# A change to a kernel

A Trainium2 kernel in raw Bass. Each change is traced through the code before it is run; then its result is given, and at the end why.

## The inputs

From the reference program:

~~~python
D_MODEL = 1024
BATCH = 1
SEQ = 256
DEPTH = 2
CTX_LEN = 256
GRID_W = 64
D_MIX = D_MODEL
DIFF_HEADS = 4
DIFF_HEAD_DIM = 32
DIFF_V_DIM = 2 * DIFF_HEAD_DIM
DIFF_WIDTH = DIFF_HEADS * DIFF_V_DIM
HGRN_HEADS = 4
HGRN_K = 128
HGRN_V = 128
HGRN_WIDTH = HGRN_HEADS * HGRN_V
HGRN_CHUNK = 32
SWA_Q_HEADS = 4
SWA_KV_HEADS = 2
SWA_GROUP = SWA_Q_HEADS // SWA_KV_HEADS
SWA_HEAD_DIM = 64
SWA_WIDTH = SWA_Q_HEADS * SWA_HEAD_DIM
WINDOW = 128
Q_BLOCK = 128
D_FF = 2816
N_EXPERTS = 8
TOP_K = 2
ROPE_BASE = 10000.0
NORM_EPS = 1e-6
IN_SIZES = (DIFF_WIDTH,) * 3 + (HGRN_WIDTH,) * 5 + (SWA_WIDTH, SWA_KV_HEADS * SWA_HEAD_DIM, SWA_KV_HEADS * SWA_HEAD_DIM)
D_IN = sum(IN_SIZES)
N_DENSE = (DEPTH + 1) // 2
N_MOE = DEPTH // 2
F32 = jnp.float32
kernel_name = 'hymba_style_diffusion_hybrid_trunk'
_drawn_inputs = setup_inputs
def setup_inputs(seed: int = 0) -> dict:
    key = jax.random.key(seed)
    ks = jax.random.split(key, 24)
    nrm = lambda k, shape, s: jax.random.normal(k, shape, F32) * s
    gain = lambda k, shape: 1.0 + 0.02 * jax.random.normal(k, shape, F32)
    return {
        'x': nrm(ks[0], (BATCH, SEQ, D_MODEL), 1.0),
        'c': nrm(ks[1], (BATCH, D_MODEL), 1.0),
        'ctx': nrm(ks[2], (BATCH, CTX_LEN, D_MODEL), 1.0),
        'c_ctx': nrm(ks[3], (D_MODEL,), 1.0),
        'ada_w': nrm(ks[4], (DEPTH, D_MODEL, 6 * D_MODEL), 0.5 * D_MODEL ** -0.5),
        'ada_b': nrm(ks[5], (DEPTH, 6 * D_MODEL), 0.02),
        'norm_mix_g': gain(ks[6], (DEPTH, D_MODEL)),
        'norm_ffn_g': gain(ks[7], (DEPTH, D_MODEL)),
        'w_in': nrm(ks[8], (DEPTH, D_MODEL, D_IN), D_MODEL ** -0.5),
        'w_out': nrm(ks[9], (DEPTH, D_MIX, D_MODEL), D_MIX ** -0.5),
        'diff_qk_norm_g': gain(ks[10], (DEPTH, 2, DIFF_HEAD_DIM)),
        'diff_lambda': nrm(ks[11], (DEPTH, 4, DIFF_HEAD_DIM), 0.1),
        'diff_subln_g': gain(ks[12], (DEPTH, DIFF_V_DIM)),
        'hgrn_lb_logits': nrm(ks[13], (2, DEPTH, HGRN_WIDTH), 0.5),
        'hgrn_norm_g': gain(ks[14], (DEPTH, HGRN_V)),
        'swa_qk_norm_g': gain(ks[15], (DEPTH, 2, SWA_HEAD_DIM)),
        'swa_sink': nrm(ks[16], (DEPTH, SWA_Q_HEADS), 0.5),
        'ffn_w1': nrm(ks[17], (N_DENSE, D_MODEL, D_FF), D_MODEL ** -0.5),
        'ffn_w3': nrm(ks[18], (N_DENSE, D_MODEL, D_FF), D_MODEL ** -0.5),
        'ffn_w2': nrm(ks[19], (N_DENSE, D_FF, D_MODEL), D_FF ** -0.5),
        'moe_router': nrm(ks[20], (N_MOE, D_MODEL, N_EXPERTS), D_MODEL ** -0.5),
        'moe_w1': nrm(ks[21], (N_MOE, N_EXPERTS, D_MODEL, D_FF), D_MODEL ** -0.5),
        'moe_w3': nrm(ks[22], (N_MOE, N_EXPERTS, D_MODEL, D_FF), D_MODEL ** -0.5),
        'moe_w2': nrm(ks[23], (N_MOE, N_EXPERTS, D_FF, D_MODEL), D_FF ** -0.5),
    }
def setup_inputs(seed=0):
    import zlib
    import numpy as np
    out = dict(_drawn_inputs(seed))
    spreads = {}
    factors = {'norm_mix_g': 6.389,
     'norm_ffn_g': 3.872,
     'diff_qk_norm_g': 8.0,
     'diff_lambda': 2.712,
     'diff_subln_g': 50.52,
     'hgrn_lb_logits': 8.0,
     'hgrn_norm_g': 6.904,
     'swa_qk_norm_g': 8.0,
     'swa_sink': 8.0}
    for name, (base, spread) in spreads.items():
        noise = np.random.default_rng([zlib.crc32(name.encode()), seed]).standard_normal(out[name].shape)
        drawn = base * np.exp(spread * noise) if base else spread * noise
        out[name] = jnp.asarray(drawn.astype(out[name].dtype))
    for name, factor in factors.items():
        out[name] = (out[name] * factor).astype(out[name].dtype)
    return out
~~~

## The kernel

This version passes the check below. Parts that the changes do not touch are left out, as marked.

~~~python
from contextlib import ExitStack
import math
import numpy as np
import concourse.bass as bass
import concourse.mybir as mybir
F32 = mybir.dt.float32
U8 = mybir.dt.uint8
BF16 = mybir.dt.bfloat16
I32 = mybir.dt.int32
ALU = mybir.AluOpType
ACT = mybir.ActivationFunctionType
AX = mybir.AxisListType
P = 128
D = 1024
KC = D // P
NT = 4
# ... lines 17 to 19 left out
D_FF = 2816
FC = D_FF // P
# ... lines 22 to 25 left out
NH = 4
C_AQK, C_AV, C_BQ, C_BI, C_BFF, C_BFB, C_BG, C_C = 0, 512, 768, 1280, 1792, 2304, 2816, 3328
LEVELS = [1, 2, 4, 8, 16, 32, 64]
FT = [(0, 512), (512, 512), (1024, 512), (1536, 512), (2048, 512), (2560, 256)]
# ... lines 30 to 32 left out
K_AT = {k: sum(K_WIDTH[j] for j in range(k)) for k in K_WIDTH}
# ... lines 34 to 82 left out
def trunk(nc, t):
    ctx = ExitStack()
    with ctx:
# ... lines 86 to 88 left out
        def S(name):
            if name not in sems:
                sems[name] = ctx.enter_context(nc.semaphore(name))
            return sems[name]
        X = sb("X", [P, NT, D])
# ... lines 94 to 114 left out
        STAT = sb("STAT", [P, 3, 96])
        PS = ctx.enter_context(nc.psum_tensor("PS", [P, 8, 512], F32))
        def B(i):
            return PS[:, i, :]
# ... lines 119 to 121 left out
        def A(at, *shape):
            n = int(np.prod(shape))
            a = int(at * 256)
            v = ARENA[:, a:a + n]
            names = "abcde"[:len(shape)]
            if len(shape) == 1:
                return v
            return v.rearrange(f"p ({' '.join(names)}) -> p {' '.join(names)}", **dict(zip(names[1:], shape[1:])))
# ... lines 130 to 144 left out
        XN = A(24, NT, D)
        HT = A(0, KC, 512)
        TMP = A(108, NT, 512)
        TMP2 = A(116, NT, 512)
        QKT = A(108, 4, 512)
        CT = A(116, 3, 512)
        AST = A(122, 6, 32, 2)
        EX = A(24, 4, 2, 512)
# ... lines 153 to 158 stand in the diff
        YT = A(24, 2, 512)
        ADAB = [A(124, 512), A(101, 512)]
        MROW = [A(126, 512), A(103, 512)]
        def parts(at, kib, *shape):
            v = ARENA[:, 256 * at:256 * (at + kib)].bitcast(BF16).rearrange(
                "p (h a b) -> p h a b", h=2, b=shape[-1])
            return v[:, 0], v[:, 1]
        ACTH, ACTL = parts(16, 44, FC, 512)
        HTH, HTL = parts(113, 16, KC, 512)
        MTH, MTL = parts(0, 16, KC, 512)
        WSPLIT = [parts(61 + 16 * i, 16, KC, 512) for i in range(2)]
        HSPLIT = [parts(145 + 8 * i, 8, KC // 2, 512) for i in range(2)]
        UT = A(93, 4, 512)
        FTMP = A(61, 8, 512)
        in_layer0 = {
# ... lines 174 to 178 left out
            "o_added": 2 * NT, "out_mm": 2 * NT}
# ... lines 180 to 183 left out
        for step in ("s", "mx", "nb", "exp", "r", "ratio", "p", "pt", "at", "pv", "o"):
            in_layer0["a_" + step] = 2 * NH * NT
        def since(L, name):
            return L * in_layer0[name]
# ... lines 188 to 195 left out
        def rows_of(v):
            return v.rearrange("p k n -> p (k n)").rearrange("p (c n) -> p c n", n=D)
        def item(key, place, pieces, used, split=False, part=lambda v: v):
            loads[place] += 16 * len(pieces)
            it = dict(place=place, full=loads[place], raw=part(RAW_AT[place]),
                      place_free=sorted({free[b] for b in BLOCKS[place] if b in free}),
                      loads=[(ada_view(RAW_AT[place]) if where == "ada" else
# ... lines 203 to 207 left out
            if split:
                kind = "H" if place[0] == "H" else "W"
                users = slot_users[kind]
                hi, lo = (HSPLIT if kind == "H" else WSPLIT)[len(users) % 2]
                it["number"] = len(slot_users["H"]) + len(slot_users["W"]) + 1
                it["hi"], it["lo"] = part(hi), part(lo)
# ... lines 214 to 228 left out
                    ("bi", "N", C_BI, 512, "act"), ("bg", "N", C_BG, 512, "act")):
                for u in (lat if key == "bg" else range(4)):
                    out.append((key, u, kind, c0, w, eng))
            return out
        def ada_view(v):
            return v.rearrange("p k n -> p (k n)").rearrange("p (k n) -> p k n", n=2048)
        def ada_item(L, j, place):
# ... lines 236 to 250 stand in the diff
                    ada_item(0, j, ("R0", "R1", "E0", "E1")[j])
            units = proj_units(L)
            for g, key in enumerate(dict.fromkeys(u[0] for u in units)):
                c0, w = next((u[3], u[4]) for u in units if u[0] == key)
                last = max(i for i, u in enumerate(units) if u[0] == key)
                if key == "c":
                    pieces = [(slice(64 * n, 64 * n + 64), cols(t["w_in"][L], C_C + 64 * h, 64))
                              for n, h in enumerate((0, 2, 1, 3))]
                    pieces.append((slice(256, 512), cols(t["w_in"][L], C_C + 256, 256)))
                else:
                    pieces = [(slice(0, w), cols(t["w_in"][L], c0, w))]
                item((key, L), f"R{g % 2}", pieces, ("proj_mm", since(L, "proj_mm") + last + 1))
                if L == 0:
                    for j in {1: (4, 5, 6, 7), 2: (8, 9), 3: (10, 11)}.get(g, ()):
                        ada_item(0, j, ("E2", "E1")[j % 2])
            n_out = NT if L == 0 else 2
            for h in range(2):
                for half in range(2):
                    item(("out", L, h, half), f"H{half}",
                         [(slice(0, 512), cols(t["w_out"][L], 512 * h, 512)[:, 4 * half:4 * half + 4, :])],
                         ("out_half", 2 * L + h + 1) if half == 0 else ("out_mm", since(L, "out_mm") + n_out * (h + 1)),
                         split=True)
            if L == 0:
                for key in FFN_LOADS:
                    n = key[-1]
                    place = {"w1": "R0", "w3": "R0", "ada": "R1", "w2": f"R{n % 2}"}[key[0]]
                    if key[0] == "ada":
                        ada_item(1, n, place)
                    elif key[0] == "w2":
                        rows = min(4 * P, D_FF - 4 * P * n)
                        src = t["ffn_w2"][0][4 * P * n:4 * P * n + rows, :].rearrange("(c p) n -> p c n", p=P)
                        item(key, place, [(None, src)], ("ffn_y_mm", n + 1), split=True,
                             part=lambda v, r=rows // P: v[:, 0:2 * r, :])
                    else:
                        f0, w = FT[n]
                        item(key, place, [(slice(0, w), cols(t["ffn_" + key[0]][0], f0, w))],
                             ("ffn_u_mm" if key[0] == "w1" else "ffn_v_mm", 4 * n + w // P),
# ... lines 288 to 292 left out
        def act_split(act, key):
# ... lines 294 to 296 left out
            act.activation(it["hi"], raw, ACT.Copy).then_inc(S("split_hi"), 1)
        def dve_split(dve, key):
            it = items[key]
            dve.wait_ge(S("split_hi"), it["number"])
            dve.tensor_tensor(it["lo"], it["raw"], it["hi"], ALU.subtract).then_inc(S("split_lo"), 1)
        def pe_parts(pe, key):
            it = items[key]
            pe.wait_ge(S("split_lo"), it["number"])
            return it["hi"], it["lo"]
        def gate(L, which, r):
            return GATE[:, which, r, :] if L == 0 else GATE[:, 0, 1 - which, :]
        ENG = ("pe", "act", "dve", "pool")
        stage_count = {e: 0 for e in ENG}
        def stage_end(eng, me):
            eng.drain().then_inc(S(f"{me}_stage_done"), 1)
            stage_count[me] += 1
            for other in ENG:
                if other != me:
                    eng.wait_ge(S(f"{other}_stage_done"), stage_count[me])
# ... lines 316 to 321 left out
        def ada_steps(L, i):
            turned = [("turned", 0, 0)]
            if i == 0:
                return turned
            return turned + [("gate", 2 * (i - 1) + half, r) for half in range(2) for r in rng(L)]
# ... lines 327 to 329 left out
        for L in range(DEPTH):
# ... lines 331 to 335 left out
        def pe_ada_mm(pe, L, j):
            i, kk = divmod(j, 4)
            w = ada_view(raw_full(pe, ("ada", L, j)))
            ps = B(ADA_ACC)
            if kk == 0:
                if 3 * L + i >= 1:
                    pe.wait_ge(S("ada_row"), 3 * L + i)
                if (L, i) in ((0, 2), (1, 0)):
                    pe.wait_ge(S("ada_cp"), ada_first[L, i])
            for n in range(2):
                for g in range(4):
                    mm = pe.matmul(ps[32 * g:32 * g + 32, :], SC[:, 2 * kk + n, :], w[:, n, 512 * g:512 * g + 512],
                                   start=kk == 0 and n == 0, stop=False)
            if kk == 3:
                if i == 0:
                    pe.wait_ge(S("adab_loaded"), 16 * (L + 1))
                for g in range(4):
                    at = K_AT[K_E12] + 2 * (4 * i + g)
                    mm = pe.matmul(ps[32 * g:32 * g + 2, :], K[0:12, at:at + 2], ADAB[L][0:12, :], start=False, stop=True)
            mm.then_inc(S("ada_mm"), 1)
        def act_ada_row(act, L, i):
            act.wait_ge(S("ada_mm"), 12 * L + 4 * i + 4)
            if 3 * L + i >= 1:
                act.wait_ge(S("ada_spread"), ada_first[L, i])
            act.activation(MROW[L], B(ADA_ACC), ACT.Copy).then_inc(S("ada_row"), 1)
        def pe_ada_spread(pe, L, i, step):
            kind, g, r = ada_steps(L, i)[step]
            n, b = ada_first[L, i] + step, ada_bank(L, i)
            if step == 0:
                pe.wait_ge(S("ada_row"), 3 * L + i + 1)
            if n >= 1:
                pe.wait_ge(S("ada_cp"), n)
            if kind == "turned":
                for c in range(4):
                    mm = pe.matmul(B(b)[:, 8 * c:8 * c + 8], MROW[L][:, P * c:P * c + P], kc(K_SEL8), start=True, stop=True)
            else:
                rows = slice(32 * g, 32 * g + 2)
                sel = K[rows, K_AT[K_SELT] + P * r:K_AT[K_SELT] + P * r + P]
                mm = pe.matmul(B(b), sel, MROW[L][rows, :], start=True, stop=True)
            mm.then_inc(S("ada_spread"), 1)
        def dve_ada_cp(dve, L, i, step):
            kind, g, r = ada_steps(L, i)[step]
            b = ada_bank(L, i)
            dve.wait_ge(S("ada_spread"), ada_first[L, i] + step + 1)
            if kind == "gate":
                half = g % 2
                dve.tensor_copy(gate(L, i - 1, r)[:, 512 * half:512 * half + 512], B(b)).then_inc(S("ada_cp"), 1)
                return
            src = B(b)[:, 0:32].rearrange("p (c m h r) -> p m h c r", c=4, m=2, h=2)
            for m in {0: (0, 1), 1: (3,), 2: (4,)}[i]:
                ins = dve.tensor_copy(MT[:, L, m, :, :].rearrange("p (h c) r -> p h c r", h=2), src[:, m % 2])
            ins.then_inc(S("ada_cp"), 1)
        def dve_ada_gain(dve, L, m):
            g = {1: GMIX, 4: GFFN}[m]
            dve.wait_ge(S("ada_cp"), ada_first[L, 0 if m == 1 else 2] + 1)
            dve.scalar_tensor_tensor(out=MT[:, L, m, :, :], in0=MT[:, L, m, :, :], scalar=1.0, in1=bc(g[:, L, :], 2, 2),
# ... lines 392 to 407 stand in the diff
            if v == 1:
                act_split(act, SPLIT_ITEMS[0])
            for k in range(1, KC, 2):
                act.wait_ge(S(n + "tp"), KC * v + k + 1)
                for r in sorted({x // 2 for x in tt}):
# ... lines 413 to 420 stand in the diff
                pool.wait_ge(S("filled"), 2)
            pool.tensor_scalar(STAT[:, 1, a:b], STAT[:, 0, a:b], 1.0 / D, EPS, ALU.mult, ALU.add).then_inc(S(n + "ms"), 1)
            pool.wait_ge(S(n + "ms"), v + 1)
            pool.tensor_tensor(STAT[:, 2, a:b], STAT[:, 1, a:b], NEGH[:, 0:b - a], ALU.pow).then_inc(S(n + "rstd"), 1)
        def dve_norm(dve, L, which):
            n, tt, v = "norm_", norm_tiles(L, which), 2 * L + which
# ... lines 427 to 429 left out
            for x in tt:
                dve.tensor_scalar(XN[:, x, :], X[:, x, :], STAT[:, 2, x:x + 1], None, ALU.mult).then_inc(S(n + "xn"), 1)
            if v == 0:
                dve_ada_cp(dve, 0, 0, 0)
                dve_ada_gain(dve, 0, 1)
                dve.wait_ge(S("ada_gained"), 1)
            if v == 1:
                dve_split(dve, SPLIT_ITEMS[0])
            for k in range(0, KC, 2):
                dve.wait_ge(S(n + "tp"), KC * v + k + 1)
                for r in sorted({x // 2 for x in tt}):
                    dve.tensor_scalar(HT[:, k, 256 * r:256 * r + 256], B(k % 4)[:, 256 * r:256 * r + 256],
                                      MT[:, L, 3 * which + 1, k, r:r + 1], MT[:, L, 3 * which, k, r:r + 1],
                                      ALU.mult, ALU.add).then_inc(S(n + "ht_dve"), 1)
        def pe_norm(pe, L, which):
            n, tt, v = "norm_", norm_tiles(L, which), 2 * L + which
            nr = len({x // 2 for x in tt})
            pe.wait_ge(S(n + "xn"), 4 * v + len(tt))
            for k in range(KC):
                if v == 0 and k == 4:
                    pe_ada_spread(pe, 0, 0, 0)
                if k >= 4:
                    pe.wait_ge(S(n + ("ht_act" if k % 2 else "ht_dve")), 8 * v + nr * ((k - 4) // 2 + 1))
                for x in tt:
# ... lines 454 to 457 left out
        def proj_places(L):
            seen = {"act": 0, "dve": 0}
            for n, (key, u, kind, c0, w, eng) in enumerate(proj_units(L)):
# ... lines 461 to 467 left out
        for i, at in ((1, (6, 6, 6, 7, 7)), (2, (16, 16, 17, 17, 18))):
            for step in range(5):
                ADA_IN_PROJ.setdefault(at[step], []).append(("spread", i, step))
        def proj_part(L, key, u, w):
            late = L == DEPTH - 1 and (key == "bq" or key in ("aqk", "c") and u in CTX_TILES)
            return slice(256, 512) if late else slice(0, 512 if key in ("bff", "bfb", "bq") else w)
# ... lines 474 to 507 left out
        def act_proj_one(act, L, n):
            key, u, kind, w, eng, bank, i = list(proj_places(L))[n]
            act.wait_ge(S("proj_mm"), since(L, "proj_mm") + n + 1)
            if key == "bq":
                part = proj_part(L, key, u, w)
                act.activation(Q[:, u, part], B(bank)[:, part], ACT.Silu).then_inc(S("proj_act"), 1)
            elif key in ("bi", "bg"):
                act.activation((V if key == "bi" else G)[:, u, :], B(bank), ACT.Copy).then_inc(S("proj_act"), 1)
# ... lines 516 to 549 left out
        def dve_qk(dve, L):
# ... lines 551 to 557 left out
            dve.tensor_reduce(STAT[:, 0, 0:64], TMP.rearrange("p a (g d) -> p (a g) d", d=32), AX.X, ALU.add).then_inc(S(n + "ss"), 1)
            dve.tensor_reduce(STAT[:, 0, 64:88].rearrange("p (a g) -> p a g", g=6),
                              TMP2[:, :, 0:384].rearrange("p a (g d) -> p a g d", d=64), AX.X, ALU.add).then_inc(S(n + "ss"), 1)
            dve.wait_ge(S(n + "rstd"), since(L, n + "rstd") + 2)
            dve.tensor_tensor(a3, a3, bc(STAT[:, 2, 0:64], 2, 32), ALU.mult).then_inc(S(n + "x"), 1)
            for x in range(NT):
                v = CQKV[:, x, 0:384].rearrange("p (g d) -> p g d", d=64)
                dve.tensor_tensor(v, v, bc(STAT[:, 2, 64 + 6 * x:70 + 6 * x], 2, 64), ALU.mult).then_inc(S(n + "x"), 1)
# ... lines 566 to 574 left out
        def pool_qk(pool, L):
            n = "qk_"
            pool.wait_ge(S(n + "ss"), since(L, n + "ss") + 2)
            pool.tensor_scalar(STAT[:, 1, 0:64], STAT[:, 0, 0:64], 1.0 / 32, EPS, ALU.mult, ALU.add).then_inc(S(n + "ms"), 1)
            pool.tensor_scalar(STAT[:, 1, 64:88], STAT[:, 0, 64:88], 1.0 / 64, EPS, ALU.mult, ALU.add).then_inc(S(n + "ms"), 1)
            pool.wait_ge(S(n + "ms"), since(L, n + "ms") + 2)
            pool.tensor_tensor(STAT[:, 2, 0:64], STAT[:, 1, 0:64], NEGH[:, :], ALU.pow).then_inc(S(n + "rstd"), 1)
            pool.tensor_tensor(STAT[:, 2, 64:88], STAT[:, 1, 64:88], NEGH[:, 0:24], ALU.pow).then_inc(S(n + "rstd"), 1)
            pool.wait_ge(S(n + "gained"), since(L, n + "gained") + 4)
            for x in LAT_TILES:
                for src, dim, g, kcos, ksin in ((AQK[:, x, :], 32, 16, K_C32, K_S32),
# ... lines 586 to 601 left out
                    pool.tensor_tensor(src, TMP[:, x, 0:w], TMP2[:, x, 0:w], ALU.add).then_inc(S(n + "rotated"), 1)
# ... lines 603 to 693 left out
        def pool_levels(pool, L):
# ... lines 695 to 746 left out
        def act_states(act, L):
            n = "s_"
            rows, nt = out_rows(L)
            act.activation(G[:, rows, :], G[:, rows, :], ACT.Silu).then_inc(S(n + "g"), 1)
            for i in range(3):
                for d in range(2):
# ... lines 753 to 755 left out
                    act.activation(KDT[:, d, :, :], B(4 * (i % 2) + d).rearrange("p (h k) -> p h k", k=P),
                                   ACT.Copy).then_inc(S(n + "kd"), 1)
            for j in range(nt):
                act.wait_ge(S(n + "o"), since(L, n + "o") + j + 1)
                for h in range(NH):
                    act.activation(SQJ[:, j, P * h:P * h + P], B(j)[:, P * h:P * h + P], ACT.Square,
                                   accum_out=STAT[:, 0, 48 + NH * j + h:49 + NH * j + h]).then_inc(S(n + "sq"), 1)
        def dve_states(dve, L):
# ... lines 764 to 766 left out
            for i in range(3):
                for d in range(2):
# ... lines 769 to 772 left out
                    for h in range(NH):
# ... lines 774 to 776 left out
                        else:
                            total = TB[d][:, NT * h + x:NT * h + x + 1]
                            dve.scalar_tensor_tensor(out=SST[:, i, d, h, :], in0=SST[:, i - 1, d, h, :], scalar=total,
                                                     in1=ps, op0=ALU.mult, op1=ALU.add).then_inc(S(n + "st"), 1)
# ... lines 781 to 787 left out
        def pool_states(pool, L):
            nt = out_rows(L)[1]
            for n, dim, a, ready in (("dp_", 64, 0, L + 1), ("s_", 128, 48, since(L, "s_sq") + NH * nt)):
                pool.wait_ge(S("dp_ss" if n == "dp_" else "s_sq"), ready)
                b = a + NH * nt
                pool.tensor_scalar(STAT[:, 1, a:b], STAT[:, 0, a:b], 1.0 / dim, EPS, ALU.mult, ALU.add).then_inc(S(n + "ms"), 1)
                pool.wait_ge(S(n + "ms"), L + 1)
                pool.tensor_tensor(STAT[:, 2, a:b], STAT[:, 1, a:b], NEGH[:, 0:b - a], ALU.pow).then_inc(S(n + "rstd"), 1)
# ... lines 796 to 798 left out
        def dve_post(dve, L, step):
# ... lines 800 to 804 left out
            elif step == 1:
                dve.wait_ge(S(n + "sq"), L + 1)
                dve.tensor_reduce(STAT[:, 0, 0:NH * nt].rearrange("p (a g) -> p a g", g=NH),
                                  sq.rearrange("p a (g d) -> p a g d", d=64), AX.X, ALU.add).then_inc(S(n + "ss"), 1)
# ... lines 809 to 812 left out
            elif step == 4:
                dve.wait_ge(S(n + "rstd"), L + 1)
                for j, x in enumerate(tiles(L)):
                    mv = MIXAC[:, x, 0:256].rearrange("p (g d) -> p g d", d=64)
                    dve.tensor_tensor(mv, mv, bc(STAT[:, 2, NH * j:NH * j + NH], 2, 64), ALU.mult).then_inc(S(n + "x"), 1)
# ... lines 818 to 837 left out
        def act_qkt(act, L):
            for b in range(0, 7, 2):
                act.wait_ge(S("t_tp"), since(L, "t_tp") + b + 1)
                act.activation(QKT[:, b, :] if b < 4 else CT[:, b - 4, :], B(b), ACT.Copy).then_inc(S("t_act"), 1)
# ... lines 842 to 848 left out
        def pe_att(pe, L):
# ... lines 850 to 854 left out
            for s in range(len(us) + 3):
# ... lines 856 to 877 left out
                if 2 <= s < len(us) + 2:
                    u = s - 2
                    pe.wait_ge(S(n + "p"), since(L, n + "p") + u + 1)
                    if u >= 1:
                        pe.wait_ge(S(n + "at"), since(L, n + "at") + u)
# ... lines 883 to 885 left out
                if s >= 3:
                    u = s - 3
                    kind, h, x = us[u]
                    pe.wait_ge(S(n + "at"), since(L, n + "at") + u + 1)
# ... lines 890 to 896 left out
        def act_att(act, L):
            n, us = "a_", units(L)
            act_proj_one(act, L, FIRST)
            for s in range(len(us) + 3):
                if s < len(us):
# ... lines 902 to 906 left out
                    if kind == "D":
                        for m in range(2):
                            ins = act.activation(EX[:, s % 4, m, 0:nk], B(2 * (s % 2) + m)[:, 0:nk], ACT.Exp,
                                                 bias=AST[:, 1, s, m:m + 1], scale=32 ** -0.5,
                                                 accum_out=AST[:, 2, s, m:m + 1])
# ... lines 912 to 919 left out
                if 2 <= s < len(us) + 2:
# ... lines 921 to 925 left out
                    act.activation(AT[:, u % 2, 0:nk], B(4)[:, 0:nk], ACT.Copy).then_inc(S(n + "at"), 1)
            act_proj_one(act, L, len(proj_units(L)) - 1)
        def dve_att(dve, L):
            n, us = "a_", units(L)
            for s in range(len(us) + 4):
# ... lines 931 to 937 left out
                if s < len(us):
# ... lines 939 to 947 left out
                    else:
                        dve.tensor_reduce(AST[:, 0, s, 0:1], B(2 * (s % 2))[:, 0:nk], AX.X, ALU.max).then_inc(S(n + "mx"), 1)
# ... lines 950 to 952 left out
                if 1 <= s <= len(us):
# ... lines 954 to 957 left out
                    if kind == "D":
# ... lines 959 to 964 left out
                        dve.scalar_tensor_tensor(out=e, in0=EX[:, u % 4, 1, 0:nk], scalar=AST[:, 5, u, 0:1], in1=e,
                                                 op0=ALU.mult, op1=ALU.add).then_inc(S(n + "p"), 1)
                    else:
                        dve.tensor_tensor(AST[:, 5, u, 0:1], AST[:, 2, u, 0:1], AST[:, 3, u, 0:1], ALU.add).then_inc(S(n + "ratio"), 1)
# ... lines 969 to 977 left out
        def pe_out(pe, L):
# ... lines 979 to 986 left out
            for h in range(2):
                for half in range(2):
                    hi, lo = pe_parts(pe, ("out", L, h, half))
                    for i, x in enumerate(ts):
                        for j in range(KC // 2):
                            k = 4 * half + j
                            for m, (a, b) in enumerate(((MTH, hi), (MTH, lo), (MTL, hi))):
# ... lines 994 to 999 left out
        def act_out(act, L):
            n, a = "o_", P * tiles(L)[0]
            for half in range(2):
                act_split(act, ("out", L, 0, half))
            for k in range(KC):
                act.wait_ge(S(n + "tp"), KC * L + k + 1)
# ... lines 1006 to 1011 stand in the diff
            for half in range(2):
                dve_split(dve, ("out", L, 0, half))
            for k in range(KC):
                dve.wait_ge(S(n + "mt_hi"), KC * L + k + 1)
                dve.tensor_tensor(MTL[:, k, a:], B(k % 4)[:, a:], MTH[:, k, a:],
                                  ALU.subtract).then_inc(S(n + "mt_lo"), 1)
            for half in range(2):
                dve_split(dve, ("out", L, 1, half))
            for h in range(2):
                for j, x in enumerate(ts):
                    i = len(ts) * h + j
                    dve.wait_ge(S("out_mm"), since(L, "out_mm") + i + 1)
                    if i >= 2:
                        dve.wait_ge(S(n + "added"), since(L, n + "added") + i - 1)
                    c = slice(512 * h, 512 * h + 512)
# ... lines 1027 to 1060 stand in the diff
                        for w in (hi, lo):
                            if c == 0 and w is lo:
                                pe.wait_ge(S("split_lo"), number)
                            for k in range(KC):
                                if i == 0 and key[0] == "w1" and w is hi:
                                    pe.wait_ge(S("in_lo"), k + 1)
                                for x in (HTH, HTL) if w is hi else (HTH,):
                                    mm = pe.matmul(B(b0 + i % 3), w[:, k, P * c:P * c + P], x[:, k, :],
# ... lines 1069 to 1135 stand in the diff
        RAW = [A(12 * s, 3 * D) for s in range(NSLOT)]
        WHI = [v.bitcast(BF16).rearrange("p (n two) -> p n two", two=2)[:, :, 1] for v in RAW]
        WLO = [A(96 + 6 * s, 3 * D // 2).bitcast(BF16) for s in range(NSLOT)]
        UA = A(144, 2, HB * SLOTS)
        AEH = UA.bitcast(BF16).rearrange("p a (n two) -> p a n two", two=2)[:, :, :, 1]
        AEL = A(152.5, HB * SLOTS).bitcast(BF16).rearrange("p (a n) -> p a n", a=2)
        HE = A(157, KC * SLOTS).bitcast(BF16).rearrange("p (k h s) -> p k h s", k=KC, h=2)
# ... lines 1143 to 1150 left out
        Y = X[:, 0:2, :]
# ... lines 1152 to 1177 left out
        def dve_route(dve):
# ... lines 1179 to 1186 left out
            for r in range(2):
                then(dve.tensor_reduce(RV[:, r, :], lg, AX.X, ALU.max))
                then(dve.tensor_tensor(RT[:, 1, :, :], lg, bc(RV[:, r, :], 2, 8), ALU.is_equal))
                then(dve.tensor_tensor(RT[:, 2, :, :], RT[:, 1, :, :], rev, ALU.mult))
                then(dve.tensor_reduce(RV[:, 2 + r, :], RT[:, 2, :, :], AX.X, ALU.max))
# ... lines 1192 to 1196 left out
            dve.tensor_tensor(RT[:, 8, :, :], RT[:, 3, :, :], RT[:, 4, :, :], ALU.add).then_inc(S("r_sel"), 1)
# ... lines 1198 to 1223 left out
        def act_route(act):
# ... lines 1225 to 1227 left out
            for j in range(4):
                act.activation(XLH[:, j // 2, 512 * (j % 2):512 * (j % 2) + 512], B(4 + j),
                               ACT.Copy).then_inc(S("r_high"), 1)
# ... lines 1231 to 1288 left out
        def pe_moe(pe):
            def uv_piece(i, q, bank0):
                pe.wait_ge(S("m_lo"), NPIECE * i + q + 1)
                hi, lo = WHI[q % NSLOT], WLO[q % NSLOT]
# ... lines 1293 to 1305 left out
            def y_piece(i, q):
                pe.wait_ge(S("m_lo"), NPIECE * i + q + 1)
                hi, lo = WHI[q % NSLOT], WLO[q % NSLOT]
                c0, c1 = YBLOCKS[q - 16]
                for c in range(c0, c1):
# ... lines 1311 to 1314 left out
                    for h in range(2):
                        at = D * (c - c0) + 512 * h
# ... lines 1317 to 1351 left out
        def act_tokens(act, i):
            for h in range(2):
                act.wait_ge(S("m_gathered"), 2 * i + h + 1)
                act.activation(HEH[:, 4 * h:4 * h + 4, :], B(GBANK + h)[:, 0:4 * SLOTS].rearrange("p (k s) -> p k s", s=SLOTS),
                               ACT.Copy).then_inc(S("m_he_hi"), 1)
        def dve_tokens(dve, i):
            for h in range(2):
                dve.wait_ge(S("m_he_hi"), 2 * i + h + 1)
                dve.tensor_tensor(HEL[:, 4 * h:4 * h + 4, :], B(GBANK + h)[:, 0:4 * SLOTS].rearrange("p (k s) -> p k s", s=SLOTS),
                                  HEH[:, 4 * h:4 * h + 4, :], ALU.subtract).then_inc(S("m_he_lo"), 1)
# ... lines 1362 to 1365 left out
        def act_output(act):
            for h in range(2):
                act.activation(YE[0:SLOTS, 512 * h:512 * h + 512], B(YBANK + h)[0:SLOTS, :], ACT.Copy).then_inc(S("m_ye"), 1)
        def act_silu_u(act, i, half):
            for n, (b0, b1) in enumerate(GROUPS):
                act.wait_ge(S("m_full"), FULL * i + 6 * half + n + 1)
                act.activation(UA[:, half, SLOTS * b0:SLOTS * b1], B(UBANK + n)[:, 0:SLOTS * (b1 - b0)],
                               ACT.Silu).then_inc(S("m_u"), 1)
        def dve_add(dve, x, count):
            for h in range(2):
                dve.wait_ge(S("m_scattered"), count + h + 1)
                v = Y[:, x, 512 * h:512 * h + 512]
                dve.tensor_tensor(v, B(YBANK + h), v, ALU.add).then_inc(S("m_added"), 1)
        def dve_hidden(dve, i, half):
# ... lines 1380 to 1385 left out
            dve.tensor_tensor(AEL[:, half, :], UA[:, half, :], AEH[:, half, :], ALU.subtract).then_inc(S("m_ae_lo"), 1)
# ... lines 1387 to 1398 left out
        def dve_moe(dve):
            def body(i, e):
                for q in range(NPIECE):
                    n = piece_words(q)
                    dve.wait_ge(S(f"m_raw{q % NSLOT}"), 16 * (3 * i + q // NSLOT + 1))
                    dve.tensor_tensor(WLO[q % NSLOT][:, 0:n], RAW[q % NSLOT][:, 0:n], WHI[q % NSLOT][:, 0:n],
                                      ALU.subtract).then_inc(S("m_lo"), 1)
# ... lines 1406 to 1429 left out
        def dve_moe_last(dve):
            for j in range(4):
                v = Y[:, j // 2, 512 * (j % 2):512 * (j % 2) + 512]
                dve.tensor_tensor(v, B(4 + j), v, ALU.add).then_inc(S("y_added"), 1)
            dve.wait_ge(S("y_added"), 4)
        def dve_last(dve):
            dve.tensor_tensor(Y, Y, gate(1, 1, 1).unsqueeze(1).to_broadcast([P, 2, D]), ALU.mult).then_inc(S("y_gated"), 1)
            dve.wait_ge(S("y_gated"), 1)
            dve.tensor_tensor(X[:, 2:4, :], X[:, 2:4, :], Y, ALU.add).then_inc(S("x_done"), 1)
# ... lines 1439 to 1455 left out
        def dve_setup(dve):
# ... lines 1457 to 1472 left out
            dve.tensor_tensor(LBT[:, 2, :, :], l1, LBT[:, 0, :, :], ALU.subtract).then_inc(S("lb_ready"), 1)
# ... lines 1474 to 1496 left out
        def act_silu_c(act):
            act.wait_ge(S("filled"), 1)
            act.wait_ge(S("vecs_copied"), 1)
            act.activation(SC[:, :, 0:2], B(ROWS_BANK)[:, 0:16].rearrange("p (r k) -> p k r", r=2),
                           ACT.Silu).then_inc(S("sc_ready"), 1)
# ... lines 1502 to 1509 left out
        def _(sp):
# ... lines 1511 to 1513 left out
            sp.dma_start(X[:, 0:2, :], t["ctx"][0].rearrange("(a p) n -> p a n", p=P)).then_inc(S("ctx_loaded"), 16)
            sp.dma_start(X[:, 2:4, :], t["x"][0].rearrange("(a p) n -> p a n", p=P)).then_inc(S("x_loaded"), 16)
# ... lines 1516 to 1529 left out
            sp.dma_start(t["out"][0].rearrange("(a p) n -> p a n", p=P), X[:, 2:4, :]).then_inc(S("stored"), 16)
            sp.wait_ge(S("stored"), 16)
        @block.tensor
        def _(pe):
# ... lines 1534 to 1536 left out
            for j in range(4):
                pe_ada_mm(pe, 0, j)
            for L in range(DEPTH):
                for stage in (lambda e, l: pe_norm(e, l, 0), pe_mix, pe_levels, pe_states, pe_out):
                    stage(pe, L)
                    stage_end(pe, "pe")
# ... lines 1543 to 1549 left out
                stage_end(pe, "pe")
            pe_moe_first(pe)
            stage_end(pe, "pe")
            pe_moe(pe)
            stage_end(pe, "pe")
            pe_moe_last(pe)
            stage_end(pe, "pe")
        @block.scalar
        def _(act):
            act_load(act)
            act_silu_c(act)
            for L in range(DEPTH):
                for stage in (lambda e, l: act_norm(e, l, 0), act_mix, None, act_states, act_out):
                    if stage:
                        stage(act, L)
                    stage_end(act, "act")
# ... lines 1566 to 1569 left out
                    act_route(act)
                stage_end(act, "act")
            act_tokens(act, 0)
            stage_end(act, "act")
            act_moe(act)
            stage_end(act, "act")
            stage_end(act, "act")
# ... lines 1577 to 1587 stand in the diff
        @block.vector
        def _(dve):
            dve_fill(dve)
            for L in range(DEPTH):
                dve_norm(dve, L, 0)
                stage_end(dve, "dve")
                dve_mix(dve, L)
                stage_end(dve, "dve")
                dve_levels(dve, L)
                stage_end(dve, "dve")
                dve_states(dve, L)
                stage_end(dve, "dve")
                dve_out(dve, L)
                stage_end(dve, "dve")
# ... lines 1602 to 1606 left out
                stage_end(dve, "dve")
# ... lines 1608 to 1610 left out
            stage_end(dve, "dve")
            dve_moe(dve)
            stage_end(dve, "dve")
            stage_end(dve, "dve")
# ... lines 1615 to 1619 left out
def kernel(**inputs):
# ... lines 1621 to 1629 left out
    t["out"] = nc.dram_tensor("out_x", (1, 256, D), F32, kind="ExternalOutput").ap()
# ... lines 1631 to 1633 left out
~~~

## The check

Each version is built for the chip and then run in the instruction-level simulator with its race detector on. The run must end, and the outputs must be finite and agree with the reference within bounds. A version can fail by a data race, a semaphore race, a deadlock, NaN or inf, wrong values, a read of memory that it has not written, or a refusal by the build. The simulator fills memory that was never written with NaN and refuses most reads of bytes that still belong to an earlier tile.

## Change 1, to the kernel above

~~~diff
--- before.py
+++ after.py
@@ -153,6 +153,7 @@
         AT = A(124, 2, 512)
         SQ = A(124, NT, 256)
         SQJ = A(40, NT, 512)
+        SQX = [A(0, NT, D), A(93, NT, D)]
         LAMV = A(68, DEPTH, 4, 32)
         ROWS = A(57, P)
         MASKF = A(60, len(LEVELS) * P)
@@ -236,15 +237,11 @@
             i, kk = divmod(j, 4)
             src = t["ada_w"][L].rearrange("(k p) n -> p k n", p=P)[:, 2 * kk:2 * kk + 2, 2048 * i:2048 * i + 2048]
             item(("ada", L, j), place, [("ada", src)], ("ada_mm", 12 * L + j + 1))
-        FFN_ITEMS = []
-        for n in range(len(FT)):
-            FFN_ITEMS += [("w1", n), ("ada", 1, 2 * n), ("w3", n), ("ada", 1, 2 * n + 1)]
-        FFN_ITEMS += [("w2", n) for n in range(6)]
-        SPLIT_ITEMS = [key for key in FFN_ITEMS if key[0] != "ada"]
-        FFN_LOADS = [SPLIT_ITEMS[0], ("ada", 1, 0), SPLIT_ITEMS[1]]
-        for j in range(1, 12):
-            FFN_LOADS += [SPLIT_ITEMS[j + 1], ("ada", 1, j)]
-        FFN_LOADS += SPLIT_ITEMS[13:]
+        SPLIT_ITEMS = [(w, n) for n in range(len(FT)) for w in ("w1", "w3")] + [("w2", n) for n in range(6)]
+        ADA_CHUNKS = {40 * (j + 1) // 12: j for j in range(12)}
+        FFN_LOADS = [(4 * (m - 2) + 1, 0, key) for m, key in enumerate(SPLIT_ITEMS)]
+        FFN_LOADS += [(0 if j == 0 else 40 * j // 12, 1, ("ada", 1, j)) for j in range(12)]
+        FFN_LOADS = [key for _, _, key in sorted(FFN_LOADS, key=lambda load: load[:2])]
         for L in range(DEPTH):
             if L == 0:
                 for j in range(4):
@@ -392,16 +389,24 @@
                                      op0=ALU.add, op1=ALU.mult).then_inc(S("ada_gained"), 1)
         def norm_tiles(L, which):
             return list(range(NT)) if which == 0 else list(tiles(L))
+        def act_squares(act, v):
+            L, which = divmod(v, 2)
+            tt = norm_tiles(L, which)
+            for j, x in enumerate(tt):
+                if v == 0 and x % 2 == 0:
+                    act.wait_ge(S("ctx_loaded" if x == 0 else "x_loaded"), 16)
+                if v == 2:
+                    act.wait_ge(S("ffn_added"), 2 * x + 2)
+                if which == 1:
+                    act.wait_ge(S("o_added"), since(L, "o_added") + len(tt) + j + 1)
+                act.activation(SQX[v > 0][:, x, :], X[:, x, :], ACT.Square,
+                               accum_out=STAT[:, 0, x:x + 1]).then_inc(S("norm_ss"), 1)
         def act_norm(act, L, which):
             n, tt, v = "norm_", norm_tiles(L, which), 2 * L + which
             if v == 0:
                 act_setup(act)
-            for x in tt:
-                if v == 0 and x % 2 == 0:
-                    act.wait_ge(S("ctx_loaded" if x == 0 else "x_loaded"), 16)
-                act.activation(A(0, D), X[:, x, :], ACT.Square,
-                               accum_out=STAT[:, 0, x:x + 1]).then_inc(S(n + "ss"), 1)
-                act.wait_ge(S(n + "ss"), 4 * v + tt.index(x) + 1)
+            if v == 0:
+                act_squares(act, 0)
             if v == 0:
                 act_ada_row(act, 0, 0)
                 act.wait_ge(S("ada_gained"), 1)
@@ -413,8 +418,9 @@
                     act.activation(HT[:, k, 256 * r:256 * r + 256], B(k % 4)[:, 256 * r:256 * r + 256], ACT.Identity,
                                    bias=MT[:, L, 3 * which, k, r:r + 1],
                                    scale=MT[:, L, 3 * which + 1, k, r:r + 1]).then_inc(S(n + "ht_act"), 1)
-        def pool_norm(pool, L, which):
-            n, tt, v = "norm_", norm_tiles(L, which), 2 * L + which
+        def pool_norm(pool, v):
+            n, (L, which) = "norm_", divmod(v, 2)
+            tt = norm_tiles(L, which)
             a, b = tt[0], tt[-1] + 1
             pool.wait_ge(S(n + "ss"), 4 * v + len(tt))
             if v == 0:
@@ -1006,6 +1012,7 @@
                 act.activation(MTH[:, k, a:], B(k % 4)[:, a:], ACT.Copy).then_inc(S(n + "mt_hi"), 1)
             for half in range(2):
                 act_split(act, ("out", L, 1, half))
+            act_squares(act, 2 * L + 1)
         def dve_out(dve, L):
             n, ts = "o_", list(tiles(L))
             a = P * ts[0]
@@ -1027,34 +1034,52 @@
                     dve.tensor_tensor(YT[:, i % 2, :], B(i), gate(L, 0, x // 2)[:, c], ALU.mult).then_inc(S(n + "gated"), 1)
                     dve.wait_ge(S(n + "gated"), since(L, n + "gated") + i + 1)
                     dve.tensor_tensor(X[:, x, c], X[:, x, c], YT[:, i % 2, :], ALU.add).then_inc(S(n + "added"), 1)
+        def ffn_chunks(key):
+            m = SPLIT_ITEMS.index(key)
+            return range(4 * m, 4 * m + FT[key[1]][1] // P)
         def pe_ffn(pe):
             pending = []
-            for key in FFN_ITEMS:
-                if key[0] == "ada":
-                    pe_ada_mm(pe, 1, key[2])
-                    if key[2] % 4 == 3:
-                        pending = [(key[2] // 4, step) for step in range(len(ada_steps(1, key[2] // 4)))]
-                elif key[0] == "w2":
+            for key in SPLIT_ITEMS:
+                if key[0] == "w2":
                     if key[1] == 0:
                         for i, step in pending:
                             pe_ada_spread(pe, 1, i, step)
                         pe.wait_ge(S("ada_cp"), ada_end(1, 2))
                     hi, lo = (v.rearrange("p k n -> p (k n)") for v in pe_parts(pe, key))
-                    for c in range(4 * key[1], min(4 * key[1] + 4, FC)):
-                        if c == 0 or c >= 20:
-                            pe.wait_ge(S("ffn_lo"), FC - 2 if c == 0 else c + 1)
+                    cs = range(4 * key[1], min(4 * key[1] + 4, FC))
+                    last = key[1] == 5
+                    def y_block(c, x):
+                        for n, (a, w) in enumerate(((ACTH, hi), (ACTH, lo), (ACTL, hi))):
+                            for h in range(2):
+                                at = D * (c - 4 * key[1]) + 512 * h
+                                mm = pe.matmul(B(2 * x + h), a[:, c, P * x:P * x + P], w[:, at:at + 512],
+                                               start=c == 0 and n == 0, stop=c == FC - 1 and n == 2)
+                        return mm
+                    if last:
+                        pe.wait_ge(S("ffn_lo"), FC)
                         for x in range(NT):
-                            for n, (a, w) in enumerate(((ACTH, hi), (ACTH, lo), (ACTL, hi))):
-                                for h in range(2):
-                                    at = D * (c - 4 * key[1]) + 512 * h
-                                    mm = pe.matmul(B(2 * x + h), a[:, c, P * x:P * x + P], w[:, at:at + 512],
-                                                   start=c == 0 and n == 0, stop=c == FC - 1 and n == 2)
+                            for c in cs:
+                                mm = y_block(c, x)
+                            mm.then_inc(S("ffn_y"), 1)
+                        continue
+                    for c in cs:
+                        if c == 0:
+                            pe.wait_ge(S("ffn_lo"), FC - 2)
+                        for x in range(NT):
+                            mm = y_block(c, x)
                     mm.then_inc(S("ffn_y_mm"), 1)
                 else:
                     b0, sem, ev = (0, "ffn_u_mm", "ffn_u") if key[0] == "w1" else (3, "ffn_v_mm", "ffn_act")
                     hi, lo, number = items[key]["hi"], items[key]["lo"], items[key]["number"]
                     pe.wait_ge(S("split_hi"), number)
-                    for c in range(FT[key[1]][1] // P):
+                    for c, chunk in enumerate(ffn_chunks(key)):
+                        if chunk in ADA_CHUNKS:
+                            j = ADA_CHUNKS[chunk]
+                            pe_ada_mm(pe, 1, j)
+                            if j % 4 == 3:
+                                pending = [(j // 4, step) for step in range(len(ada_steps(1, j // 4)))]
+                        elif pending:
+                            pe_ada_spread(pe, 1, *pending.pop(0))
                         i = 4 * key[1] + c
                         if i >= 3:
                             pe.wait_ge(S(ev), i - 2)
@@ -1069,67 +1094,73 @@
                                                    start=k == 0 and w is hi and x is HTH,
                                                    stop=k == KC - 1 and w is lo)
                         mm.then_inc(S(sem), 1)
-                        if pending:
-                            i_ada, step = pending.pop(0)
-                            pe_ada_spread(pe, 1, i_ada, step)
         def act_ffn(act):
             for k in range(KC):
                 act.wait_ge(S("norm_ht_act" if k % 2 else "norm_ht_dve"), 8 + 2 * (k // 2 + 1))
                 act.activation(HTH[:, k, :], HT[:, k, :], ACT.Copy).then_inc(S("in_hi"), 1)
-            for key in FFN_ITEMS:
-                if key in SPLIT_ITEMS[:-1]:
+            for key in SPLIT_ITEMS:
+                if key != SPLIT_ITEMS[-1]:
                     act_split(act, SPLIT_ITEMS[SPLIT_ITEMS.index(key) + 1])
-                if key[0] == "ada":
-                    if key[2] % 4 == 3:
-                        act_ada_row(act, 1, key[2] // 4)
-                elif key[0] != "w2":
-                    for i in range(4 * key[1], min(4 * key[1] + 4, FC)):
-                        if key[0] == "w1":
-                            act.wait_ge(S("ffn_u_mm"), i + 1)
-                            if i >= 4:
-                                act.wait_ge(S("ffn_lo"), i - 3)
-                            act.activation(UT[:, i % 4, :], B(i % 3), ACT.Silu).then_inc(S("ffn_u"), 1)
-                        else:
-                            act.wait_ge(S("ffn_act"), i + 1)
-                            act.activation(ACTH[:, i, :], UT[:, i % 4, :], ACT.Copy).then_inc(S("ffn_hi"), 1)
+                if key[0] == "w2":
+                    continue
+                for c, chunk in enumerate(ffn_chunks(key)):
+                    if ADA_CHUNKS.get(chunk, 0) % 4 == 3:
+                        act_ada_row(act, 1, ADA_CHUNKS[chunk] // 4)
+                    i = 4 * key[1] + c
+                    if key[0] == "w1":
+                        act.wait_ge(S("ffn_u_mm"), i + 1)
+                        if i >= 4:
+                            act.wait_ge(S("ffn_lo"), i - 3)
+                        act.activation(UT[:, i % 4, :], B(i % 3), ACT.Silu).then_inc(S("ffn_u"), 1)
+                    else:
+                        act.wait_ge(S("ffn_act"), i + 1)
+                        act.activation(ACTH[:, i, :], UT[:, i % 4, :], ACT.Copy).then_inc(S("ffn_hi"), 1)
+            act_squares(act, 2)
         def dve_ffn(dve):
             for k in range(KC):
                 dve.wait_ge(S("in_hi"), k + 1)
                 dve.tensor_tensor(HTL[:, k, :], HT[:, k, :], HTH[:, k, :], ALU.subtract).then_inc(S("in_lo"), 1)
-            pending = None
-            for key in FFN_ITEMS:
-                if key in SPLIT_ITEMS[:-1]:
+            pending = []
+            for key in SPLIT_ITEMS:
+                if key == ("w2", 0):
+                    for i, step in pending:
+                        dve_ada_cp(dve, 1, i, step)
+                    dve_ada_gain(dve, 1, 4)
+                if key != SPLIT_ITEMS[-1]:
                     dve_split(dve, SPLIT_ITEMS[SPLIT_ITEMS.index(key) + 1])
-                if key[0] == "ada":
-                    if key[2] % 4 == 3:
-                        pending = key[2] // 4
-                else:
-                    if pending is not None:
-                        for step in range(len(ada_steps(1, pending))):
-                            dve_ada_cp(dve, 1, pending, step)
-                        if pending != 1:
-                            dve_ada_gain(dve, 1, 1 if pending == 0 else 4)
-                        pending = None
+                if key[0] == "w2":
+                    continue
+                chunks = ffn_chunks(key)
+                for c, chunk in enumerate(chunks):
+                    if ADA_CHUNKS.get(chunk, 0) % 4 == 3:
+                        j = ADA_CHUNKS[chunk]
+                        pending = [(j // 4, step) for step in range(len(ada_steps(1, j // 4)))]
+                    elif pending and chunk not in ADA_CHUNKS:
+                        i_ada, step = pending.pop(0)
+                        dve_ada_cp(dve, 1, i_ada, step)
+                        if i_ada == 0:
+                            dve_ada_gain(dve, 1, 1)
                     if key[0] == "w3":
-                        chunks = range(4 * key[1], min(4 * key[1] + 4, FC))
-                        for i in chunks:
-                            dve.wait_ge(S("ffn_u"), i + 1)
-                            dve.wait_ge(S("ffn_v_mm"), i + 1)
-                            dve.tensor_tensor(UT[:, i % 4, :], B(3 + i % 3), UT[:, i % 4, :],
-                                              ALU.mult).then_inc(S("ffn_act"), 1)
-                        for i in chunks:
-                            dve.wait_ge(S("ffn_hi"), i + 1)
-                            dve.tensor_tensor(ACTL[:, i, :], UT[:, i % 4, :], ACTH[:, i, :],
-                                              ALU.subtract).then_inc(S("ffn_lo"), 1)
-            dve.wait_ge(S("ffn_y_mm"), 6)
-            for i in range(8):
-                x, h = i // 2, i % 2
-                dve.tensor_tensor(FTMP[:, i, :], B(i), gate(0, 1, x // 2)[:, 512 * h:512 * h + 512],
-                                  ALU.mult).then_inc(S("ffn_gated"), 1)
-            for i in range(8):
-                x, c = i // 2, slice(512 * (i % 2), 512 * (i % 2) + 512)
-                dve.wait_ge(S("ffn_gated"), i + 1)
-                dve.tensor_tensor(X[:, x, c], X[:, x, c], FTMP[:, i, :], ALU.add)
+                        i = 4 * key[1] + c
+                        dve.wait_ge(S("ffn_u"), i + 1)
+                        dve.wait_ge(S("ffn_v_mm"), i + 1)
+                        dve.tensor_tensor(UT[:, i % 4, :], B(3 + i % 3), UT[:, i % 4, :],
+                                          ALU.mult).then_inc(S("ffn_act"), 1)
+                if key[0] == "w3":
+                    for c in range(len(chunks)):
+                        i = 4 * key[1] + c
+                        dve.wait_ge(S("ffn_hi"), i + 1)
+                        dve.tensor_tensor(ACTL[:, i, :], UT[:, i % 4, :], ACTH[:, i, :],
+                                          ALU.subtract).then_inc(S("ffn_lo"), 1)
+            for x in range(NT):
+                dve.wait_ge(S("ffn_y"), x + 1)
+                for h in range(2):
+                    dve.tensor_tensor(FTMP[:, 2 * x + h, :], B(2 * x + h), gate(0, 1, x // 2)[:, 512 * h:512 * h + 512],
+                                      ALU.mult).then_inc(S("ffn_gated"), 1)
+                for h in range(2):
+                    c = slice(512 * h, 512 * h + 512)
+                    dve.wait_ge(S("ffn_gated"), 2 * x + h + 1)
+                    dve.tensor_tensor(X[:, x, c], X[:, x, c], FTMP[:, 2 * x + h, :], ALU.add).then_inc(S("ffn_added"), 1)
         SLOTS = 96
         NPIECE, NSLOT = 24, 8
         HALF, HB = D_FF // 2, FC // 2
@@ -1577,11 +1608,16 @@
         @block.gpsimd
         def _(pool):
             for L in range(DEPTH):
-                for stage in (lambda e, l: pool_norm(e, l, 0), pool_qk, pool_levels, pool_states, None):
-                    if stage:
-                        stage(pool, L)
+                if L == 0:
+                    pool_norm(pool, 0)
+                stage_end(pool, "pool")
+                for stage in (pool_qk, pool_levels, pool_states):
+                    stage(pool, L)
                     stage_end(pool, "pool")
-                pool_norm(pool, L, 1)
+                pool_norm(pool, 2 * L + 1)
+                stage_end(pool, "pool")
+                if L == 0:
+                    pool_norm(pool, 2)
                 stage_end(pool, "pool")
             for _ in range(3):
                 stage_end(pool, "pool")
~~~

### Trace

1. The hunks, in order.
- `SQX` is new: `A(0, NT, D)` covers arena KiB 0-16 and `A(93, NT, D)` covers 93-109.
- `FFN_ITEMS` goes. `SPLIT_ITEMS`, `ADA_CHUNKS` and a sorted `FFN_LOADS` replace it (places R0, R1).
- `act_squares` moves the squares out of `act_norm` (STAT row 0, `norm_ss`). `pool_norm` now takes `v`.
- `act_out` ends with `act_squares(act, 2 * L + 1)`.
- `pe_ffn` runs the ada matmuls and spreads per chunk, orders the last w2 item by tile, and uses a new `ffn_y`.
- `act_ffn` and `dve_ffn` follow the chunks. The tail goes tile by tile with `FTMP` and a new `ffn_added`. `act_squares(act, 2)` closes `act_ffn`.
- The gpsimd block is rearranged.

2. Pool stages. Layer 0 ends a stage after norm 0, qk, levels, states, norm 1 and norm 2, which is six. Layer 1 has one empty stage, three stages, norm 3 and one empty stage, also six. The old code had 5 + 1. `norm_ss` reaches 4, 8, 12 and 14; `pool_norm` waits for `4 * v + len(tt)`, also 4, 8, 12 and 14. The counts close.

3. Are the squares read too early? For v=1, `o_added` of tile j's second half is count 4 + j + 1, exactly the wait. For v=3 it is 2 + j + 1 past layer 0's 8. For v=2, `ffn_added` for tile x is 2x + 2, and each tile now makes two increments. X is final at each read.

4. What lies under `SQX`? At v=0, KiB 0-16 is also HT. HT's writers come after `norm_tp`, which follows XN, rstd and `norm_ss`. At v=2, tiles 0 and 1 cover UT (93-101), whose last DVE use precedes `ffn_added`. Tile 2 covers `ADAB[1]` and `MROW[1]` (101-105), whose PE reads precede `ffn_y`. At v=1 the same bytes would clash with the DMA into `ADAB[1]` if that load were issued before the out stage ends. The load's line is left out, so this stays open.

5. Can the new load order deadlock? `ADA_CHUNKS` is {3:0, 6:1, 10:2, 13:3, 16:4, 20:5, 23:6, 26:7, 30:8, 33:9, 36:10, 40:11}. The w1/w3 chunks are 0-39, then 40, 41 and 44, 45, so every key occurs. The sort gives w1_0, w3_0, ada0, m2, ada1, m3, ada2, m4, ada3, m5, ada4, ada5, m6 and so on. Ada j+1 waits in R1 for `ada_mm` of j, at chunk c_j in item q. To reach c_j, PE needs items up to q+1 split, and item q+1 has sort key 4q - 3, below c_j. Last case: m11 (key 37) sits behind ada11 (36), which waits for chunk 36 in item 9. That chunk needs only items up to 10 (key 33). No cycle.

6. Does the missing sixth `ffn_y_mm` hang anything? `("w2", 5)` is registered as used at `("ffn_y_mm", 6)`, but `continue` skips that increment. Releasing R0 only after matmul use would already have stalled the old code: PE's fourth w1 chunk waits for `ffn_u` 1, which ACT makes only after splitting w3 from R0. So raw places are freed by splitting, and the used value guards a WSPLIT slot. Item 17 is the last W user. No printed wait needs 6.

7. FTMP against the weights. `A(61, 8, 512)` is 61-77, which is `WSPLIT[0]`. The last w2 is W user 17, and 17 % 2 = 1 puts it at 77-93. Item 16's matmuls come before `ffn_y` 1. DVE reads banks 2x and 2x+1 while PE has moved on to 2x+2 and up. The tail closes.

8. Spread steps, PE against DVE. Both set `pending` at chunks 13, 26 and 40 and pop one step at each chunk not in `ADA_CHUNKS`. For i=0 the step is at 14. For i=1 they start at 27. `act_ada_row` on ACT stands before the same chunk and waits for `ada_mm` 16, 20 and 24, made by PE at that chunk ahead of its own matmul. The sequences agree.

9. The last group, i=2. `ada_steps(1, 2)` has one "turned" step plus two halves for each r in `rng(1)`. The definition of `rng` is left out, but `gate(1, which, r)` ignores r and layer 1 gates only tiles 2 and 3, so r is 1 alone and there are 3 steps. They fall at chunks 41, 44 and 45, leaving nothing for the `("w2", 0)` branch. In the old order ada 11 stood after w3_5, so DVE's copies came after every multiply of w3_5.

10. What now guards the banks when PE starts w2_0? PE waits for `ada_cp` at `ada_end(1, 2)`, for `split_lo` of item 12, and for `ffn_lo` at `FC - 2` = 20. Then `y_block(0, 1)` with h=1 writes `B(3)`. DVE's reader of `B(3)` is the multiply for i=21: `B(3 + i % 3)`, 21 % 3 = 0.

11. Each wait, tested against that multiply.
- `ada_cp` gets its last count at chunk 45 from `dve_ada_cp`, which stands before `if key[0] == "w3"` in the same trip, hence before the i=21 multiply.
- `split_lo` of item 12 comes from `dve_split` at the start of item 11, earlier still.
- `ffn_lo` 20 is chunk i=19, in item 9.

None comes after the multiply.

12. Do other paths order it? PE's own `ffn_v_mm` 22 releases the multiply, so that edge runs the wrong way. PE last awaits `ffn_act` at 19, for i=21. `ffn_lo` at `FC` is awaited only at w2_5, after c=0 has been written. By contrast, the ACT read of `B(0)` for i=21 closes: ACT splits item 12 after that SiLU, and `split_lo` 12 follows it. The i=20 multiply on `B(5)` precedes the chunk 45 copy on the in-order DVE queue.

13. Effect. PE's write of bank 3 and DVE's read of bank 3 cover the same 128 partitions with nothing between them. PE has six 512-column matmuls on banks 0 and 1 first, plus one on bank 2, so values may come out right in time. The Trainium skill's PSUM page says such accesses need a semaphore by bank and quadrant, since hardware does not arbitrate.

14. Weighing. The unordered pair on `B(3)` follows from the printed order and holds on every schedule, provided `rng(1)` has one element. With two elements, two copies would remain for w2_0 and would close it. The `ADAB[1]` load is the other open point, also a race if it fails. Counts, loads and the FTMP tail close. The forecast is a data race between DVE's last gate multiply and PE's first w2 matmuls.

Verdict before the run: it fails with a data race (chance of passing: 21 in 100).

### Result

The version failed with a data race.

~~~text
PsumBankConflict: PSUM bank conflict (core 0): DVE READ(PS) and the earlier PE WRITE(PS) both use PSUM bank 3, partitions 0-31, and nothing orders them: the earlier instruction is PE instruction #2485 and engine DVE is only synchronized with PE instructions through #2473.
Prior Instruction I-3298 :  PE Matmult out=[dt.float32@PS_set+1536:[[4096, 128], [1, 512]]] in=[dt.bfloat16@ARENA_set+31744:[[82432, 128], [1, 512]], dt.bfloat16@ARENA_set+19584:[[82432, 128], [1, 128]]] start_tensor_calc=False stop_tensor_calc=False tile_size=(128, 128) tile_position=(0, 0) 
Current Instruction I-8552 : DVE TensorTensor wait:S[ffn_v_mm]>=22 out=[dt.float32@ARENA_set+24320:[[41216, 128], [1, 512]]] in=[dt.float32@PS_set+1536:[[4096, 128], [1, 512]], dt.float32@ARENA_set+24320:[[41216, 128], [1, 512]]] op=AluOpType.mult  update:S[ffn_act]++1
~~~

## Trying a fix

Steps 10 to 12 found it. DVE's multiply for i=21, waiting `ffn_v_mm` >= 22, reads `B(3)` after PE #2485 wrote it in `y_block(0, 1)`. A repair must hold `c == 0` until `ffn_act` reaches `FC`, the increment of that very multiply.

~~~diff
--- before.py
+++ after.py
@@ -1066,4 +1066,5 @@
                         if c == 0:
                             pe.wait_ge(S("ffn_lo"), FC - 2)
+                            pe.wait_ge(S("ffn_act"), FC)
                         for x in range(NT):
                             mm = y_block(c, x)
~~~

`ffn_act` makes one increment per multiply, 22 in all, so the wait covers every DVE read of banks 3 to 5. The last multiply needs only `ffn_u` 22 and `ffn_v_mm` 22, both available before w2_0, so no cycle arises. The `ADAB[1]` load is awaited before the point of failure, which makes its race unlikely. The tile-by-tile tail and `act_squares(act, 2)` had not finished when the run stopped and carry most of the remaining risk. Chance of passing: 84 in 100.

The patched version passed the check.

The patched version passes, though it was not run on a chip. The wait cures the fault. It also holds `y_block(0, 0)`, which writes only banks 0 and 1, so that overlap is given up; a wait before `x == 1` would keep it, so the repair need not hold all of `c == 0`. On "needs only `ffn_u` 22 and `ffn_v_mm` 22": in DVE's queue the multiply also follows the chunk 45 `dve_ada_cp`, which waits for `ada_spread`. PE issues that spread before w2_0.

## Why change 1 failed

Two engines on one PSUM bank and quadrant need an order, by the message and by the Trainium skill's PSUM page. In the first kernel DVE made the last `dve_ada_cp` copies at `("w2", 0)`, after all of w3_5's multiplies, so PE's `ada_cp` wait covered them. The change moved the last copy to chunk 45, ahead of the i=21 multiply, and that wait no longer covers it. By that page overlapping accesses raise an error and corrupt data, so on a chip the result could be wrong; this was not run.

The trace in hindsight. The forecast before the run was right. Steps 10 to 12 decided it, naming bank 3, the i=21 multiply and the waits that miss it. Step 9 inferred `rng(1)` from the printed gates, its definition being left out. The message supports one element: with two, the remaining copies would have followed the multiply, and PE's `ada_cp` wait would have ordered it. The `ADAB[1]` load that step 4 left open gave no reported race in the patched version, which keeps `SQX` unchanged. Step 6 inferred from the old code how raw places are freed; the pass agrees that no hang follows there.

To carry over. When work is moved earlier on one engine, recheck each semaphore wait that had covered other work because its increment stood after that work, here `ada_cp`. For each reused PSUM bank, find a wait that the last reader itself, or something ordered after it, satisfies.
